# Bidirectional state-space block with gating, residual and final RMS norm

A Trainium2 kernel in Tile, and a series of changes to it. Each change is traced through the code, then its result is given.

The kernel normalizes `x`, transposes it into a high and a low float32r copy (`uh`, `ul`), and projects it on TensorE into gates and into convolved `x0`, `x1`, B and C for eight groups of four heads. For each group `ssd_units` first walks the eight 128-token chunks backward, storing transposed inputs in `xb` and the backward states in `pb`. It then walks them forward, builds the decay matrix in `fb` with ScalarE and VectorE, multiplies it by the C·B product, adds both directions' states, gates and normalizes, and writes `y_d`. Python generators interleave the next group's projection with this work, and the last stage applies `w_out`, adds the residual and normalizes. Tile orders the engines against each other through the slots of the tagged tiles and the semaphores it generates.

## The inputs

The reference program's inputs, by name, type and shape:

~~~text
x: float32 [1, 1024, 1024]
norm_w: float32 [1, 1024]
ssd_w_in: float32 [1, 1024, 6208]
ssd_conv_w: float32 [1, 5, 4096]
ssd_conv_b: float32 [1, 4096]
ssd_dt_bias: float32 [1, 2, 32]
ssd_a_log: float32 [1, 2, 32]
ssd_d: float32 [1, 32]
ssd_norm_w: float32 [1, 2048]
ssd_w_out: float32 [1, 2048, 1024]
pool_w_in: float32 [0, 1024, 4096]
pool_mix_w: float32 [0, 4, 512, 512]
pool_scale: float32 [0, 2048]
pool_w_out: float32 [0, 2048, 1024]
final_norm_w: float32 [1024]
~~~

## The kernel

This version passes the check below.

~~~python
from contextlib import ExitStack
import concourse.bass as bass
import concourse.tile as tile
from concourse import bass_utils, mybir
from concourse.masks import make_identity
from concourse._compat import with_exitstack
F32 = mybir.dt.float32
R32 = mybir.dt.float32r
U32 = mybir.dt.uint32
AF = mybir.ActivationFunctionType
ALU = mybir.AluOpType
P = 128
L = 1024
DM = 1024
DI = 2048
NK = DM // P
NC = L // P
NG = 8
NH = 32
HG = NH // NG
HD = 64
CW = HG * HD
EPS = 1e-6
X0, B0, C0, DT0 = DI, 2 * DI, 2 * DI + 1024, 2 * DI + 2048
@with_exitstack
def kernel_body(
    ctx: ExitStack,
    tc: tile.TileContext,
    x: bass.AP,
    norm_w: bass.AP,
    w_in: bass.AP,
    conv_w: bass.AP,
    conv_b: bass.AP,
    dt_bias: bass.AP,
    a_log: bass.AP,
    ssd_d: bass.AP,
    ssd_norm_w: bass.AP,
    w_out: bass.AP,
    final_norm_w: bass.AP,
    out: bass.AP,
):
    nc = tc.nc
    PSUM = bass.MemoryType.PSUM
    x = x[0]
    w_in = w_in[0].rearrange("(k p) n -> p k n", p=P)
    w_out = w_out[0].rearrange("(k p) n -> p k n", p=P)
    const = ctx.enter_context(tc.tile_pool(name="const", bufs=1))
    dram = ctx.enter_context(tc.tile_pool(name="dram", bufs=1, space=bass.MemoryType.DRAM))
    ps_ip = ctx.enter_context(tc.tile_pool(name="ps_ip", bufs=2, space=PSUM))
    ps_g = ctx.enter_context(tc.tile_pool(name="ps_g", bufs=4, space=PSUM))
    def pst(name):
        return ps_g.tile([P, 512], F32, tag="g", name=name)
    ident = const.tile([P, P], F32, name="ident")
    make_identity(nc, ident)
    trif = const.tile([P, P], F32, name="trif")
    trib = const.tile([P, P], F32, name="trib")
    ones = const.tile([P, P], F32, name="ones")
    nc.vector.memset(ones, 1.0)
    nc.gpsimd.affine_select(out=trif, in_=ones, compare_op=ALU.is_ge, fill=0.0,
                            base=0, pattern=[[1, P]], channel_multiplier=-1)
    nc.gpsimd.affine_select(out=trib, in_=ones, compare_op=ALU.is_ge, fill=0.0,
                            base=0, pattern=[[-1, P]], channel_multiplier=1)
    neghalf = const.tile([P, 1], F32, name="neghalf")
    nc.vector.memset(neghalf, -0.5)
    dbc = const.tile([P, NH], F32, name="dbc")
    prm = const.tile([P, 216], F32, name="prm")
    cfb = const.tile([P, 2, NC, NH], F32, name="cfb")
    ecs = const.tile([P, 2, NC, NH], F32, name="ecs")
    wdt = const.tile([P, 2, NC, NH], F32, name="wdt")
    dcy = const.tile([P, 2, NC, NH], F32, name="dcy")
    dtb = const.tile([P, NC, NH], F32, name="dtb")
    rows_d = dram.tile([2 * NC * NH, P], F32, name="rows_d")
    y_d = dram.tile([L, DI], F32, name="y_d")
    def rstd_of(pool, ss, n, eps, name):
        m = pool.tile([P, 1], F32, tag="m1", name=name + "m")
        nc.vector.tensor_scalar(out=m, in0=ss, scalar1=1.0 / n, scalar2=eps,
                                op0=ALU.mult, op1=ALU.add)
        r = pool.tile([P, 1], F32, tag="r1", name=name + "r")
        nc.gpsimd.tensor_tensor(out=r, in0=m, in1=neghalf, op=ALU.pow)
        return r
    main = ExitStack()
    up = main.enter_context(tc.tile_pool(name="up", bufs=1))
    wp = main.enter_context(tc.tile_pool(name="wp", bufs=3))
    cp = main.enter_context(tc.tile_pool(name="cp", bufs=2))
    sp = main.enter_context(tc.tile_pool(name="sp", bufs=2))
    tp = main.enter_context(tc.tile_pool(name="tp", bufs=4))
    uh = up.tile([P, NK, L], R32, name="uh")
    ul = up.tile([P, NK, L], R32, name="ul")
    def load_split(src, kk, n, name):
        raw = wp.tile([P, kk, n], F32, tag="raw", name=name + "r")
        nc.sync.dma_start(out=raw, in_=src)
        hi = wp.tile([P, kk, n], R32, tag="wh", name=name + "h")
        lo = wp.tile([P, kk, n], R32, tag="wl", name=name + "l")
        nc.scalar.copy(hi, raw)
        nc.vector.tensor_tensor(out=lo, in0=raw, in1=hi.bitcast(F32), op=ALU.subtract)
        return hi, lo
    def load_cm(col, name, n=P):
        return load_split(w_in[:, :, col:col + n], NK, n, name)
    def load_z(g):
        return [load_split(w_in[:, 4 * i:4 * i + 4, g * CW:(g + 1) * CW], 4, CW, f"wz{g}_{i}")
                for i in range(2)]
    nwb = cp.tile([P, DM], F32, tag="xc", name="nwb", bufs=3)
    nc.sync.dma_start(out=nwb, in_=norm_w.partition_broadcast(P))
    wz0 = None
    for t in range(NC):
        xt = cp.tile([P, DM], F32, tag="bt", name=f"xt{t}")
        nc.sync.dma_start(out=xt, in_=x[t * P:(t + 1) * P, :])
        if t == 1:
            wz0 = load_z(0)
        sq = cp.tile([P, DM], F32, tag="th", name=f"sq{t}")
        ss = tp.tile([P, 1], F32, tag="ss", name=f"ss{t}")
        nc.scalar.activation(out=sq, in_=xt, func=AF.Square, accum_out=ss)
        r = rstd_of(tp, ss, DM, EPS, f"x{t}")
        u = cp.tile([P, DM], F32, tag="ct", name=f"u{t}")
        nc.vector.scalar_tensor_tensor(out=u, in0=xt, scalar=r, in1=nwb,
                                       op0=ALU.mult, op1=ALU.mult)
        for q in range(2):
            pu = pst(f"pu{t}_{q}")
            for k in range(4):
                nc.tensor.transpose(out=pu[:, k * P:(k + 1) * P],
                                    in_=u[:, (4 * q + k) * P:(4 * q + k + 1) * P],
                                    identity=ident)
            dh = uh[:, 4 * q:4 * q + 4, t * P:(t + 1) * P]
            dl = ul[:, 4 * q:4 * q + 4, t * P:(t + 1) * P]
            pv = pu.rearrange("p (k t) -> p k t", k=4)
            nc.scalar.copy(dh, pv)
            nc.vector.tensor_tensor(out=dl, in0=pv, in1=dh.bitcast(F32), op=ALU.subtract)
    pr = tp.tile([P, 2, P], F32, tag="pr", name="pr", bufs=1)
    cwr = conv_w[0].rearrange("k (t p) -> (k t) p", p=P)
    nc.sync.dma_start(out=pr[:, 0, :], in_=cwr[0:128])
    nc.sync.dma_start(out=pr[0:32, 1, :], in_=cwr[128:160])
    nc.sync.dma_start(out=pr[32:64, 1, :], in_=conv_b[0].rearrange("(t p) -> t p", p=P))
    nc.sync.dma_start(out=pr[64:80, 1, :], in_=ssd_norm_w[0].rearrange("(t p) -> t p", p=P))
    pp = pst("pp")
    nc.tensor.transpose(out=pp[:, 0:128], in_=pr[:, 0, :], identity=ident)
    nc.tensor.transpose(out=pp[:, 128:208], in_=pr[0:80, 1, :], identity=ident[0:80, 0:80])
    nc.vector.tensor_scalar(out=prm[:, 0:192], in0=pp[:, 0:192], scalar1=0.5, scalar2=None,
                            op0=ALU.mult)
    nc.vector.tensor_copy(prm[:, 192:208], pp[:, 192:208])
    nc.sync.dma_start(out=dbc, in_=ssd_d.partition_broadcast(P))
    dtbias = tp.tile([P, 2, NH], F32, tag="dtbias", name="dtbias", bufs=1)
    nc.sync.dma_start(out=dtbias, in_=dt_bias.rearrange("o d h -> o (d h)").partition_broadcast(P))
    abc = tp.tile([P, 2, NH], F32, tag="abc", name="abc", bufs=1)
    nc.sync.dma_start(out=abc, in_=a_log.rearrange("o d h -> o (d h)").partition_broadcast(P))
    gates = {}
    cms = {}
    def z_unit(g, c, wz):
        pz = pst(f"pz{g}_{c}")
        tok = slice(c * P, (c + 1) * P)
        n = 0
        for k in range(NK):
            hi, lo = wz[k // 4]
            for a, b in ((uh, hi), (uh, lo), (ul, hi)):
                nc.tensor.matmul(pz[:, 0:CW], a[:, k, tok], b[:, k % 4, :],
                                 start=n == 0, stop=n == 3 * NK - 1)
                n += 1
        gt = sp.tile([P, CW], F32, tag="gate", name=f"gate{g}_{c}", bufs=9)
        nc.scalar.activation(out=gt, in_=pz[:, 0:CW], func=AF.Tanh, scale=0.5)
        nc.vector.scalar_tensor_tensor(out=gt, in0=gt, scalar=1.0, in1=pz[:, 0:CW],
                                       op0=ALU.add, op1=ALU.mult)
        gates[g, c] = gt
    def cm_matmul(ps, w, m, half):
        hi, lo = w
        tok = slice(half * 512, (half + 1) * 512)
        n = 0
        for k in range(NK):
            for a, b in ((hi, uh), (hi, ul), (lo, uh)):
                nc.tensor.matmul(ps[0:m, tok], a[:, k, :], b[:, k, tok],
                                 start=n == 0, stop=n == 3 * NK - 1)
                n += 1
    def conv(ps, ct, tag, name):
        def w(k):
            return prm[:, k * 32 + ct:k * 32 + ct + 1]
        acc = cp.tile([P, L], F32, tag=tag, name=name, bufs=3 if tag == "xc" else 2)
        nc.scalar.activation(out=acc, in_=ps, func=AF.Identity, scale=w(2),
                             bias=prm[:, 160 + ct:161 + ct])
        for k in (0, 1, 3, 4):
            s = k - 2
            o = slice(max(0, -s), L - max(0, s))
            i = slice(max(0, s), L - max(0, -s))
            nc.vector.scalar_tensor_tensor(out=acc[:, o], in0=ps[:, i], scalar=w(k),
                                           in1=acc[:, o], op0=ALU.mult, op1=ALU.add)
        th = cp.tile([P, L], F32, tag="th", name=name + "t")
        nc.scalar.activation(out=th, in_=acc, func=AF.Tanh)
        nc.vector.scalar_tensor_tensor(out=acc, in0=th, scalar=1.0, in1=acc,
                                       op0=ALU.add, op1=ALU.mult)
        return acc
    def z_units(g, wz=None):
        if wz is None:
            wz = load_z(g)
        for c in range(NC):
            z_unit(g, c, wz)
            yield
    def cm_units(g, names):
        cols = {"x0": (X0 + g * CW, 2 * g, "xc"), "x1": (X0 + g * CW + P, 2 * g + 1, "xc"),
                "B": (B0 + g * P, 16 + g, "bt"), "C": (C0 + g * P, 24 + g, "ct")}
        for nm in names:
            col, ct, tag = cols[nm]
            w = load_cm(col, f"w{nm}{g}")
            ps = ps_ip.tile([P, L], F32, tag="ip", name=f"ip{nm}{g}")
            cm_matmul(ps, w, P, 0)
            yield
            cm_matmul(ps, w, P, 1)
            cms[g, nm] = conv(ps, ct, tag, f"{nm}_{g}")
            yield
    for _ in z_units(0, wz0):
        pass
    wd = load_cm(DT0, "wdt", 2 * NH)
    psd = ps_ip.tile([P, L], F32, tag="ip", name="psd")
    cm_matmul(psd, wd, 2 * NH, 0)
    cm_matmul(psd, wd, 2 * NH, 1)
    dsb = cp.tile([2 * NH, L], F32, tag="th", name="dsb")
    nc.scalar.copy(dsb, psd[0:2 * NH, :])
    pv = pst("pv")
    for c in range(NC):
        nc.tensor.transpose(out=pv[:, c * 64:(c + 1) * 64], in_=dsb[:, c * P:(c + 1) * P],
                            identity=ident[0:64, 0:64])
    def sm(name, tag):
        return cp.tile([P, 2, NC, NH], F32, tag=tag, name=name, bufs=3 if tag == "xc" else 2)
    FULL = [P, 2, NC, NH]
    v = sm("v", "bt")
    nc.vector.tensor_tensor(out=v, in0=pv.rearrange("p (c d h) -> p d c h", c=NC, d=2),
                            in1=dtbias.unsqueeze(2).broadcast_to(FULL), op=ALU.add)
    e = sm("e", "ct")
    nc.scalar.activation(out=e, in_=v, func=AF.Abs)
    nc.scalar.activation(out=e, in_=e, func=AF.Exp, scale=-1.0)
    s_ = sm("s_", "th")
    nc.vector.tensor_scalar(out=s_, in0=e, scalar1=2.0, scalar2=None, op0=ALU.add)
    nc.vector.reciprocal(out=s_, in_=s_)
    nc.vector.tensor_tensor(out=s_, in0=s_, in1=e, op=ALU.mult)
    q_ = sm("q_", "xc")
    nc.vector.tensor_tensor(out=q_, in0=s_, in1=s_, op=ALU.mult)
    nc.vector.tensor_scalar(out=e, in0=q_, scalar1=1.0 / 17, scalar2=None, op0=ALU.mult)
    for k in range(7, 0, -1):
        nc.vector.scalar_tensor_tensor(out=e, in0=e, scalar=1.0 / (2 * k + 1), in1=q_,
                                       op0=ALU.add, op1=ALU.mult)
    nc.vector.scalar_tensor_tensor(out=e, in0=e, scalar=1.0, in1=s_, op0=ALU.add, op1=ALU.mult)
    nc.vector.tensor_scalar(out=s_, in0=v, scalar1=0.0, scalar2=None, op0=ALU.max)
    dt = sm("dt", "xc")
    nc.vector.scalar_tensor_tensor(out=dt, in0=e, scalar=2.0, in1=s_, op0=ALU.mult, op1=ALU.add)
    nc.vector.tensor_copy(dtb, dt[:, 1])
    far = sm("far", "th")
    nc.vector.tensor_scalar(out=far, in0=v, scalar1=-18.0, scalar2=None, op0=ALU.is_lt)
    nc.vector.tensor_scalar(out=e, in0=dt, scalar1=1e-12, scalar2=None, op0=ALU.max)
    nc.scalar.activation(out=e, in_=e, func=AF.Ln)
    nc.vector.copy_predicated(e, far.bitcast(U32), v)
    nc.scalar.activation(out=abc, in_=abc, func=AF.Exp)
    nc.vector.tensor_scalar(out=abc, in0=abc, scalar1=-1.0, scalar2=None, op0=ALU.mult)
    nc.vector.tensor_tensor(out=dt, in0=dt, in1=abc.unsqueeze(2).broadcast_to(FULL), op=ALU.mult)
    pa = pst("pa")
    pt = pst("pt")
    nc.tensor.matmul(pa[:, 0:256], trif, dt[:, 0], start=True, stop=True)
    nc.tensor.matmul(pa[:, 256:512], trib, dt[:, 1], start=True, stop=True)
    nc.tensor.matmul(pt, ones, dt, start=True, stop=True)
    acs = sm("acs", "bt")
    flat = "p d c h -> p (d c h)"
    acsf = acs.rearrange(flat)
    nc.vector.tensor_copy(acsf, pa)
    nc.scalar.activation(out=ecs.rearrange(flat), in_=pa, func=AF.Exp)
    nc.scalar.activation(out=dcy.rearrange(flat), in_=pt, func=AF.Exp)
    nc.vector.tensor_tensor(out=cfb, in0=e, in1=acs, op=ALU.subtract)
    nc.vector.tensor_tensor(out=wdt.rearrange(flat), in0=pt, in1=cfb.rearrange(flat), op=ALU.add)
    nc.vector.tensor_tensor(out=cfb[:, 1], in0=cfb[:, 1], in1=cfb[:, 0], op=ALU.subtract)
    nc.scalar.activation(out=wdt, in_=wdt, func=AF.Exp)
    par = pst("par")
    for b in range(4):
        nc.tensor.transpose(out=par[:, b * P:(b + 1) * P], in_=acsf[:, b * P:(b + 1) * P],
                            identity=ident)
    rws = cp.tile([P, 4, P], F32, tag="th", name="rws")
    nc.vector.tensor_copy(rws.rearrange("p b l -> p (b l)"), par)
    nc.sync.dma_start(out=rows_d.rearrange("(b p) l -> p b l", p=P), in_=rws)
    rows_v = rows_d.rearrange("(d c h) l -> d c h l", d=2, c=NC)
    def bc4(ap, n):
        return ap.unsqueeze(2).broadcast_to([P, HG, n])
    def h4(ap):
        return ap.rearrange("p (h q) -> p h q", h=HG)
    def hsl(g, h):
        return slice(g * HG + h, g * HG + h + 1)
    def update(g, d, c, prev, ps, name):
        tag, bufs = ("pf", 2) if d == 0 else ("pb", 8)
        st = sp.tile([P, CW], F32, tag=tag, name=name, bufs=bufs)
        if prev is None:
            nc.scalar.copy(st, ps[:, 0:CW])
        else:
            nc.vector.tensor_tensor(out=h4(st), in0=h4(prev),
                                    in1=bc4(dcy[:, d, c, g * HG:(g + 1) * HG], HD), op=ALU.mult)
            nc.vector.tensor_tensor(out=st, in0=st, in1=ps[:, 0:CW], op=ALU.add)
        return st
    def state(g, d, c, xb, name):
        xw = sp.tile([P, CW], F32, tag="xw", name="xw" + name, bufs=2)
        nc.vector.tensor_tensor(out=h4(xw), in0=h4(xb[:, 0:CW]),
                                in1=bc4(wdt[:, d, c, g * HG:(g + 1) * HG], HD), op=ALU.mult)
        ps = pst("s" + name)
        nc.tensor.matmul(ps[:, 0:CW], xb[:, CW:CW + P], xw, start=True, stop=True)
        return ps
    def ssd_units(g):
        xbs, pbs = {}, {NC - 1: None}
        x0, x1, bt, ct = (cms.pop((g, n)) for n in ("x0", "x1", "B", "C"))
        for c in range(NC - 1, -1, -1):
            tok = slice(c * P, (c + 1) * P)
            pxb = pst(f"pxb{g}_{c}")
            for i, src in enumerate((x0, x1, bt)):
                nc.tensor.transpose(out=pxb[:, i * P:(i + 1) * P], in_=src[:, tok], identity=ident)
            xb = sp.tile([P, 3 * P], F32, tag="xb", name=f"xb{g}_{c}", bufs=10)
            nc.scalar.copy(xb, pxb[:, 0:3 * P])
            xbs[c] = xb
            if c > 0:
                ps = state(g, 1, c, xb, f"b{g}_{c}")
                pbs[c - 1] = update(g, 1, c, pbs[c], ps, f"pb{g}_{c - 1}")
            yield
        pf = None
        for c in range(NC):
            tok = slice(c * P, (c + 1) * P)
            xb = xbs.pop(c)
            fb = sp.tile([P, 2, HG, P], F32, tag="fb", name=f"fb{g}_{c}")
            for d in range(2):
                src = rows_v[d, c, g * HG:(g + 1) * HG, :].rearrange("h l -> (h l)")
                nc.sync.dma_start(out=fb[:, d].rearrange("p h l -> p (h l)"),
                                  in_=src.unsqueeze(0).partition_broadcast(P))
            ef = fb[:, 1]
            for h in range(HG):
                nc.scalar.activation(out=ef[:, h], in_=ef[:, h], func=AF.Identity,
                                     bias=cfb[:, 1, c, hsl(g, h)])
            nc.vector.copy_predicated(ef, trif.bitcast(U32).unsqueeze(1).broadcast_to([P, HG, P]),
                                      fb[:, 0])
            for h in range(HG):
                nc.scalar.activation(out=ef[:, h], in_=ef[:, h], func=AF.Exp,
                                     bias=cfb[:, 0, c, hsl(g, h)])
            pcb = pst(f"pcb{g}_{c}")
            nc.tensor.matmul(pcb[:, 0:P], bt[:, tok], ct[:, tok], start=True, stop=True)
            mt = sp.tile([P, HG, P], F32, tag="mt", name=f"mt{g}_{c}")
            nc.vector.tensor_tensor(out=mt, in0=ef,
                                    in1=pcb[:, 0:P].unsqueeze(1).broadcast_to([P, HG, P]),
                                    op=ALU.mult)
            cbd = tp.tile([P, 1], F32, tag="cbd", name=f"cbd{g}_{c}")
            junk = sp.tile([P, CW], F32, tag="junk", name=f"junk{g}_{c}")
            nc.vector.scalar_tensor_tensor(out=junk[:, 0:P], in0=pcb[:, 0:P], scalar=1.0, in1=ident,
                                           op0=ALU.mult, op1=ALU.mult, accum_out=cbd)
            coef = tp.tile([P, HG], F32, tag="coef", name=f"coef{g}_{c}")
            nc.vector.scalar_tensor_tensor(out=coef, in0=dtb[:, c, g * HG:(g + 1) * HG], scalar=cbd,
                                           in1=dbc[:, g * HG:(g + 1) * HG],
                                           op0=ALU.mult, op1=ALU.add)
            pyo = None
            if pf is not None or pbs[c] is not None:
                pyo = pst(f"pyo{g}_{c}")
                for d, st in ((0, pf), (1, pbs[c])):
                    if st is not None:
                        nc.tensor.matmul(pyo[:, d * CW:(d + 1) * CW], ct[:, tok], st,
                                         start=True, stop=True)
            pyd = pst(f"pyd{g}_{c}")
            y = sp.tile([P, CW], F32, tag="y", name=f"y{g}_{c}")
            for h in range(HG):
                cs = slice(h * HD, (h + 1) * HD)
                nc.tensor.matmul(pyd[:, cs], mt[:, h, :], xb[:, cs], start=True, stop=True)
            for h in range(HG):
                cs = slice(h * HD, (h + 1) * HD)
                nc.vector.scalar_tensor_tensor(out=y[:, cs], in0=xb[:, cs], scalar=coef[:, h:h + 1],
                                               in1=pyd[:, cs], op0=ALU.mult, op1=ALU.add)
            for d, st in ((0, pf), (1, pbs[c])):
                if st is None:
                    continue
                yo = sp.tile([P, CW], F32, tag="yo", name=f"yo{d}{g}_{c}")
                for h in range(HG):
                    cs = slice(h * HD, (h + 1) * HD)
                    nc.scalar.activation(out=yo[:, cs], in_=pyo[:, d * CW + h * HD:d * CW + (h + 1) * HD],
                                         func=AF.Copy, scale=ecs[:, d, c, hsl(g, h)])
                nc.vector.tensor_tensor(out=y, in0=y, in1=yo, op=ALU.add)
            if c < NC - 1:
                ps = state(g, 0, c, xb, f"f{g}_{c}")
                pf = update(g, 0, c, pf, ps, f"pf{g}_{c}")
            nc.vector.tensor_tensor(out=y, in0=y, in1=gates.pop((g, c)), op=ALU.mult)
            ss = tp.tile([P, 1], F32, tag="ss", name=f"ys{g}_{c}")
            nc.scalar.activation(out=junk, in_=y, func=AF.Square, accum_out=ss)
            r = rstd_of(tp, ss, CW, 4 * EPS, f"y{g}_{c}")
            nc.scalar.activation(out=y, in_=y, func=AF.Copy, scale=r)
            nc.sync.dma_start(out=y_d[tok, g * CW:(g + 1) * CW], in_=y)
            yield
    for _ in cm_units(0, ("B", "C", "x0", "x1")):
        pass
    for g in range(NG):
        work = ssd_units(g)
        last = g + 1 == NG
        early = iter(()) if last else cm_units(g + 1, ("B", "C", "x0"))
        late = iter(()) if last else cm_units(g + 1, ("x1",))
        zz = iter(()) if last else z_units(g + 1)
        for i in range(2 * NC):
            next(work)
            if i < NC:
                if i % 4:
                    next(early, None)
            else:
                next(zz, None)
                if i % 4 == 1:
                    next(late, None)
        for it in (work, early, late, zz):
            for _ in it:
                pass
    main.close()
    with ExitStack() as es:
        op = es.enter_context(tc.tile_pool(name="op", bufs=1))
        rp = es.enter_context(tc.tile_pool(name="rp", bufs=2))
        NO = DI // P
        fnw = op.tile([P, DM], F32, name="fnw")
        nc.sync.dma_start(out=fnw, in_=final_norm_w.rearrange("(o d) -> o d", o=1).partition_broadcast(P))
        woh = op.tile([P, NO, DM], R32, name="woh")
        wol = op.tile([P, NO, DM], R32, name="wol")
        for k in range(NO):
            raw = rp.tile([P, DM], F32, tag="raw", name=f"wo{k}")
            nc.sync.dma_start(out=raw, in_=w_out[:, k, :])
            sc = prm[:, 192 + k:193 + k]
            nc.scalar.activation(out=woh[:, k, :], in_=raw, func=AF.Copy, scale=sc)
            nc.vector.scalar_tensor_tensor(out=wol[:, k, :], in0=raw, scalar=sc,
                                           in1=woh[:, k, :].bitcast(F32),
                                           op0=ALU.mult, op1=ALU.subtract)
        for t in range(NC):
            tok = slice(t * P, (t + 1) * P)
            yt = rp.tile([P, DI], F32, tag="yt", name=f"yt{t}")
            nc.sync.dma_start(out=yt, in_=y_d[tok, :])
            xt = rp.tile([P, DM], F32, tag="xt", name=f"xr{t}")
            nc.sync.dma_start(out=xt, in_=x[tok, :])
            yh = rp.tile([P, NO, P], R32, tag="yh", name=f"yh{t}", bufs=1)
            yl = rp.tile([P, NO, P], R32, tag="yl", name=f"yl{t}", bufs=1)
            po = ps_ip.tile([P, DM], F32, tag="ip", name=f"po{t}")
            for q in range(4):
                py = pst(f"py{t}_{q}")
                for k in range(4):
                    nc.tensor.transpose(out=py[:, k * P:(k + 1) * P],
                                        in_=yt[:, (4 * q + k) * P:(4 * q + k + 1) * P],
                                        identity=ident)
                pv_ = py.rearrange("p (k t) -> p k t", k=4)
                dh = yh[:, 4 * q:4 * q + 4, :]
                nc.scalar.copy(dh, pv_)
                nc.vector.tensor_tensor(out=yl[:, 4 * q:4 * q + 4, :], in0=pv_,
                                        in1=dh.bitcast(F32), op=ALU.subtract)
            n = 0
            for k in range(NO):
                for a, b in ((yh, woh), (yh, wol), (yl, woh)):
                    for hf in range(2):
                        cs = slice(hf * 512, (hf + 1) * 512)
                        nc.tensor.matmul(po[:, cs], a[:, k, :], b[:, k, cs],
                                         start=n == 0, stop=n == 3 * NO - 1)
                    n += 1
            nc.vector.tensor_tensor(out=xt, in0=po, in1=xt, op=ALU.add)
            sq = rp.tile([P, DM], F32, tag="sq", name=f"osq{t}", bufs=1)
            ss = tpo = rp.tile([P, 1], F32, tag="oss", name=f"oss{t}")
            nc.scalar.activation(out=sq, in_=xt, func=AF.Square, accum_out=ss)
            r = rstd_of(rp, ss, DM, EPS, f"o{t}")
            nc.vector.scalar_tensor_tensor(out=xt, in0=xt, scalar=r, in1=fnw,
                                           op0=ALU.mult, op1=ALU.mult)
            nc.sync.dma_start(out=out[tok, :], in_=xt)
_INS = ["x", "norm_w", "ssd_w_in", "ssd_conv_w", "ssd_conv_b", "ssd_dt_bias", "ssd_a_log", "ssd_d",
        "ssd_norm_w", "ssd_w_out", "final_norm_w"]
_OUTS = [((1024, 1024), "float32")]
def kernel(**inputs):
    import numpy as _np
    import concourse.bacc as _bacc
    import concourse.tile as _tile
    from concourse import mybir as _mybir
    from concourse.bass_utils import run_bass_kernel_spmd as _run
    nc = _bacc.Bacc("TRN2", target_bir_lowering=False, num_devices=1)
    arrays, args = {}, []
    for name in _INS:
        a = _np.ascontiguousarray(inputs[name])
        arrays[f"in_{name}_dram"] = a
        args.append(nc.dram_tensor(f"in_{name}_dram", a.shape, _mybir.dt.from_np(a.dtype),
                                   kind="ExternalInput").ap())
    for i, (shape, dtype) in enumerate(_OUTS):
        dt = _mybir.dt.from_np(_np.dtype(dtype))
        args.append(nc.dram_tensor(f"out_{i}_dram", shape, dt, kind="ExternalOutput").ap())
    with _tile.TileContext(nc) as tc:
        kernel_body(tc, *args)
    r = _run(nc, [arrays], core_ids=[0])
    got = r.results[0]["out_0_dram"]
    return got.reshape(1, 1024, 1024)
~~~

## The check

Each version is built for the chip and then run in the instruction-level simulator with its race detector on. The run must end, and the outputs must be finite and agree with the reference within bounds. A version can fail by a data race (a PSUM bank conflict among them), a semaphore race, a deadlock, NaN or inf, wrong values, a read of memory that it has not written, or a refusal by the build. The simulator fills memory that was never written with NaN and refuses most reads of bytes that still belong to an earlier tile. Tile gives a tile its slot at its first write; tiles of one tag take their slots in the order in which the code first writes them, while other ready work may be reordered; a deadlock over slots is found when the kernel is built.

## Change 1, to the kernel above

~~~diff
--- before.py
+++ after.py
@@ -301,7 +301,7 @@
             pxb = pst(f"pxb{g}_{c}")
             for i, src in enumerate((x0, x1, bt)):
                 nc.tensor.transpose(out=pxb[:, i * P:(i + 1) * P], in_=src[:, tok], identity=ident)
-            xb = sp.tile([P, 3 * P], F32, tag="xb", name=f"xb{g}_{c}", bufs=10)
+            xb = sp.tile([P, 3 * P], F32, tag="xb", name=f"xb{g}_{c}", bufs=12)
             nc.scalar.copy(xb, pxb[:, 0:3 * P])
             xbs[c] = xb
             if c > 0:
~~~

The change raises the slot count of the `xb` tag in pool `sp` from ten to twelve and leaves every instruction as it was. Two things are to be checked: whether all pools open together with `sp` still fit in an SBUF partition, and whether each `xb` tile keeps its slot from the backward loop of `ssd_units` until its last read in the forward loop.

Open together with `sp` are `const` (12 KiB per partition), `up` with `uh` and `ul` (64), `wp` with three tags of three 4 KiB slots (36), `cp` with three `xc` slots and two each of `bt`, `th` and `ct` (36), and `tp` (2.1). The `xb` tag goes from 10 × 1.5 KiB to 12 × 1.5 KiB, which moves `sp` from 54 to 57 KiB. The sum is 207.1 KiB. The Trainium skill's page "SBUF — State Buffer" counts 224 KiB less 16 KiB of descriptor scratch, which leaves 208 KiB, so every pool is placed.

`nc.scalar.copy(xb, pxb[:, 0:3 * P])` writes one tile per chunk from c = 7 down to c = 0, so a group holds eight. Forward step c reads its tile in the `pyd` matmuls, in the `y` operation and, for c < 7, in `state`; the slot frees after all of these. Eight tiles fit in twelve slots. The next group's first four take spare slots, and its other four wait on forward reads that stand earlier in the code and need none of the new tiles. No slot is reused early and no circle forms.

Verdict: it passes the check.

Result: the version passed the check.

## Change 2, on top of change 1

~~~diff
--- before.py
+++ after.py
@@ -62,6 +62,7 @@
                             base=0, pattern=[[-1, P]], channel_multiplier=1)
     neghalf = const.tile([P, 1], F32, name="neghalf")
     nc.vector.memset(neghalf, -0.5)
+    fnw = const.tile([P, DM], F32, name="fnw")
     dbc = const.tile([P, NH], F32, name="dbc")
     prm = const.tile([P, 216], F32, name="prm")
     cfb = const.tile([P, 2, NC, NH], F32, name="cfb")
@@ -99,7 +100,7 @@
     def load_z(g):
         return [load_split(w_in[:, 4 * i:4 * i + 4, g * CW:(g + 1) * CW], 4, CW, f"wz{g}_{i}")
                 for i in range(2)]
-    nwb = cp.tile([P, DM], F32, tag="xc", name="nwb", bufs=3)
+    nwb = cp.tile([P, DM], F32, tag="xc", name="nwb")
     nc.sync.dma_start(out=nwb, in_=norm_w.partition_broadcast(P))
     wz0 = None
     for t in range(NC):
@@ -137,6 +138,7 @@
     nc.vector.tensor_scalar(out=prm[:, 0:192], in0=pp[:, 0:192], scalar1=0.5, scalar2=None,
                             op0=ALU.mult)
     nc.vector.tensor_copy(prm[:, 192:208], pp[:, 192:208])
+    nc.sync.dma_start(out=fnw, in_=final_norm_w.rearrange("(o d) -> o d", o=1).partition_broadcast(P))
     nc.sync.dma_start(out=dbc, in_=ssd_d.partition_broadcast(P))
     dtbias = tp.tile([P, 2, NH], F32, tag="dtbias", name="dtbias", bufs=1)
     nc.sync.dma_start(out=dtbias, in_=dt_bias.rearrange("o d h -> o (d h)").partition_broadcast(P))
@@ -154,7 +156,7 @@
                 nc.tensor.matmul(pz[:, 0:CW], a[:, k, tok], b[:, k % 4, :],
                                  start=n == 0, stop=n == 3 * NK - 1)
                 n += 1
-        gt = sp.tile([P, CW], F32, tag="gate", name=f"gate{g}_{c}", bufs=9)
+        gt = sp.tile([P, CW], F32, tag="gate", name=f"gate{g}_{c}", bufs=10)
         nc.scalar.activation(out=gt, in_=pz[:, 0:CW], func=AF.Tanh, scale=0.5)
         nc.vector.scalar_tensor_tensor(out=gt, in0=gt, scalar=1.0, in1=pz[:, 0:CW],
                                        op0=ALU.add, op1=ALU.mult)
@@ -171,7 +173,7 @@
     def conv(ps, ct, tag, name):
         def w(k):
             return prm[:, k * 32 + ct:k * 32 + ct + 1]
-        acc = cp.tile([P, L], F32, tag=tag, name=name, bufs=3 if tag == "xc" else 2)
+        acc = cp.tile([P, L], F32, tag=tag, name=name)
         nc.scalar.activation(out=acc, in_=ps, func=AF.Identity, scale=w(2),
                              bias=prm[:, 160 + ct:161 + ct])
         for k in (0, 1, 3, 4):
@@ -216,7 +218,7 @@
         nc.tensor.transpose(out=pv[:, c * 64:(c + 1) * 64], in_=dsb[:, c * P:(c + 1) * P],
                             identity=ident[0:64, 0:64])
     def sm(name, tag):
-        return cp.tile([P, 2, NC, NH], F32, tag=tag, name=name, bufs=3 if tag == "xc" else 2)
+        return cp.tile([P, 2, NC, NH], F32, tag=tag, name=name)
     FULL = [P, 2, NC, NH]
     v = sm("v", "bt")
     nc.vector.tensor_tensor(out=v, in0=pv.rearrange("p (c d h) -> p d c h", c=NC, d=2),
@@ -260,7 +262,6 @@
     nc.scalar.activation(out=dcy.rearrange(flat), in_=pt, func=AF.Exp)
     nc.vector.tensor_tensor(out=cfb, in0=e, in1=acs, op=ALU.subtract)
     nc.vector.tensor_tensor(out=wdt.rearrange(flat), in0=pt, in1=cfb.rearrange(flat), op=ALU.add)
-    nc.vector.tensor_tensor(out=cfb[:, 1], in0=cfb[:, 1], in1=cfb[:, 0], op=ALU.subtract)
     nc.scalar.activation(out=wdt, in_=wdt, func=AF.Exp)
     par = pst("par")
     for b in range(4):
@@ -277,14 +278,16 @@
     def hsl(g, h):
         return slice(g * HG + h, g * HG + h + 1)
     def update(g, d, c, prev, ps, name):
-        tag, bufs = ("pf", 2) if d == 0 else ("pb", 8)
+        tag, bufs = ("pf", 2) if d == 0 else ("pb", 9)
         st = sp.tile([P, CW], F32, tag=tag, name=name, bufs=bufs)
         if prev is None:
             nc.scalar.copy(st, ps[:, 0:CW])
         else:
-            nc.vector.tensor_tensor(out=h4(st), in0=h4(prev),
-                                    in1=bc4(dcy[:, d, c, g * HG:(g + 1) * HG], HD), op=ALU.mult)
-            nc.vector.tensor_tensor(out=st, in0=st, in1=ps[:, 0:CW], op=ALU.add)
+            for h in range(HG):
+                cs = slice(h * HD, (h + 1) * HD)
+                nc.vector.scalar_tensor_tensor(out=st[:, cs], in0=prev[:, cs],
+                                               scalar=dcy[:, d, c, hsl(g, h)], in1=ps[:, cs],
+                                               op0=ALU.mult, op1=ALU.add)
         return st
     def state(g, d, c, xb, name):
         xw = sp.tile([P, CW], F32, tag="xw", name="xw" + name, bufs=2)
@@ -359,12 +362,11 @@
             for d, st in ((0, pf), (1, pbs[c])):
                 if st is None:
                     continue
-                yo = sp.tile([P, CW], F32, tag="yo", name=f"yo{d}{g}_{c}")
                 for h in range(HG):
                     cs = slice(h * HD, (h + 1) * HD)
-                    nc.scalar.activation(out=yo[:, cs], in_=pyo[:, d * CW + h * HD:d * CW + (h + 1) * HD],
-                                         func=AF.Copy, scale=ecs[:, d, c, hsl(g, h)])
-                nc.vector.tensor_tensor(out=y, in0=y, in1=yo, op=ALU.add)
+                    nc.vector.scalar_tensor_tensor(
+                        out=y[:, cs], in0=pyo[:, d * CW + h * HD:d * CW + (h + 1) * HD],
+                        scalar=ecs[:, d, c, hsl(g, h)], in1=y[:, cs], op0=ALU.mult, op1=ALU.add)
             if c < NC - 1:
                 ps = state(g, 0, c, xb, f"f{g}_{c}")
                 pf = update(g, 0, c, pf, ps, f"pf{g}_{c}")
@@ -380,28 +382,21 @@
     for g in range(NG):
         work = ssd_units(g)
         last = g + 1 == NG
-        early = iter(()) if last else cm_units(g + 1, ("B", "C", "x0"))
-        late = iter(()) if last else cm_units(g + 1, ("x1",))
+        bc = iter(()) if last else cm_units(g + 1, ("B", "C"))
+        xx = iter(()) if last else cm_units(g + 1, ("x0", "x1"))
         zz = iter(()) if last else z_units(g + 1)
         for i in range(2 * NC):
             next(work)
-            if i < NC:
-                if i % 4:
-                    next(early, None)
-            else:
+            if i >= NC:
                 next(zz, None)
-                if i % 4 == 1:
-                    next(late, None)
-        for it in (work, early, late, zz):
-            for _ in it:
-                pass
+            if i % 2 == 1:
+                next(bc if i < NC else xx, None)
+        next(work, None)
     main.close()
     with ExitStack() as es:
         op = es.enter_context(tc.tile_pool(name="op", bufs=1))
         rp = es.enter_context(tc.tile_pool(name="rp", bufs=2))
         NO = DI // P
-        fnw = op.tile([P, DM], F32, name="fnw")
-        nc.sync.dma_start(out=fnw, in_=final_norm_w.rearrange("(o d) -> o d", o=1).partition_broadcast(P))
         woh = op.tile([P, NO, DM], R32, name="woh")
         wol = op.tile([P, NO, DM], R32, name="wol")
         for k in range(NO):
~~~

The change loads `fnw` early, resizes several tags, drops the `cfb[:, 1]` subtraction, fuses `update` and the `yo` step, and reschedules the projection units. Two things are to be checked: whether the biases added to `ef` before `copy_predicated` and at `Exp` sum to each direction's own coefficient, and whether two `xc` slots suffice for `x0` and `x1` under the new order.

`cfb` is `e` minus `acs`, so per direction it holds ln dt minus the running sum, and `cfb[:, 1]` now keeps the whole backward coefficient. The `Identity` step adds it to `ef`. `copy_predicated` then replaces only entries with column l ≥ partition m, and `Exp` still carries `bias=cfb[:, 0, c, hsl(g, h)]`. The Trainium skill's page "ScalarE: Activation LUTs" gives func(scale * in + bias), so an entry with l < m becomes exp(fb1[l] + cfb1[m] + cfb0[m]).

The surplus contains −acs0[m], a sum of up to 128 positive steps dt·exp(a_log). At l = m − 1 the backward sums cancel to one step, so almost nothing offsets it. fp32 ends near exp(88.7); a head averaging one per step passes that inside the chunk. Chunk 0 of group 0 meets it first, in `fb[:, 1]`.

The `xc` slots hold: the transposes read `x0` and `x1` up to i = 7, and `conv` writes the next pair at i = 11 and i = 15. The infinities in `ef` go on into `mt`.

Verdict: it produces NaN or inf.

Result: the version produced NaN or inf.

~~~text
NonfiniteError: dt.float32@fb0_0_1170_set+768:[[1024, 128], [1, 128]]_acted has 2977 nonfinite elements, 18.170166015625%
~~~

## Change 3, to the kernel above

This one passes the check and is taken as given; a later change starts from it.

~~~diff
--- before.py
+++ after.py
@@ -154,7 +154,7 @@
                 nc.tensor.matmul(pz[:, 0:CW], a[:, k, tok], b[:, k % 4, :],
                                  start=n == 0, stop=n == 3 * NK - 1)
                 n += 1
-        gt = sp.tile([P, CW], F32, tag="gate", name=f"gate{g}_{c}", bufs=9)
+        gt = sp.tile([P, CW], F32, tag="gate", name=f"gate{g}_{c}", bufs=10)
         nc.scalar.activation(out=gt, in_=pz[:, 0:CW], func=AF.Tanh, scale=0.5)
         nc.vector.scalar_tensor_tensor(out=gt, in0=gt, scalar=1.0, in1=pz[:, 0:CW],
                                        op0=ALU.add, op1=ALU.mult)
~~~

## Change 4, on top of change 3

~~~diff
--- before.py
+++ after.py
@@ -62,6 +62,7 @@
                             base=0, pattern=[[-1, P]], channel_multiplier=1)
     neghalf = const.tile([P, 1], F32, name="neghalf")
     nc.vector.memset(neghalf, -0.5)
+    fnw = const.tile([P, DM], F32, name="fnw")
     dbc = const.tile([P, NH], F32, name="dbc")
     prm = const.tile([P, 216], F32, name="prm")
     cfb = const.tile([P, 2, NC, NH], F32, name="cfb")
@@ -99,7 +100,7 @@
     def load_z(g):
         return [load_split(w_in[:, 4 * i:4 * i + 4, g * CW:(g + 1) * CW], 4, CW, f"wz{g}_{i}")
                 for i in range(2)]
-    nwb = cp.tile([P, DM], F32, tag="xc", name="nwb", bufs=3)
+    nwb = cp.tile([P, DM], F32, tag="xc", name="nwb")
     nc.sync.dma_start(out=nwb, in_=norm_w.partition_broadcast(P))
     wz0 = None
     for t in range(NC):
@@ -137,6 +138,7 @@
     nc.vector.tensor_scalar(out=prm[:, 0:192], in0=pp[:, 0:192], scalar1=0.5, scalar2=None,
                             op0=ALU.mult)
     nc.vector.tensor_copy(prm[:, 192:208], pp[:, 192:208])
+    nc.sync.dma_start(out=fnw, in_=final_norm_w.rearrange("(o d) -> o d", o=1).partition_broadcast(P))
     nc.sync.dma_start(out=dbc, in_=ssd_d.partition_broadcast(P))
     dtbias = tp.tile([P, 2, NH], F32, tag="dtbias", name="dtbias", bufs=1)
     nc.sync.dma_start(out=dtbias, in_=dt_bias.rearrange("o d h -> o (d h)").partition_broadcast(P))
@@ -171,7 +173,7 @@
     def conv(ps, ct, tag, name):
         def w(k):
             return prm[:, k * 32 + ct:k * 32 + ct + 1]
-        acc = cp.tile([P, L], F32, tag=tag, name=name, bufs=3 if tag == "xc" else 2)
+        acc = cp.tile([P, L], F32, tag=tag, name=name)
         nc.scalar.activation(out=acc, in_=ps, func=AF.Identity, scale=w(2),
                              bias=prm[:, 160 + ct:161 + ct])
         for k in (0, 1, 3, 4):
@@ -216,7 +218,7 @@
         nc.tensor.transpose(out=pv[:, c * 64:(c + 1) * 64], in_=dsb[:, c * P:(c + 1) * P],
                             identity=ident[0:64, 0:64])
     def sm(name, tag):
-        return cp.tile([P, 2, NC, NH], F32, tag=tag, name=name, bufs=3 if tag == "xc" else 2)
+        return cp.tile([P, 2, NC, NH], F32, tag=tag, name=name)
     FULL = [P, 2, NC, NH]
     v = sm("v", "bt")
     nc.vector.tensor_tensor(out=v, in0=pv.rearrange("p (c d h) -> p d c h", c=NC, d=2),
@@ -260,7 +262,6 @@
     nc.scalar.activation(out=dcy.rearrange(flat), in_=pt, func=AF.Exp)
     nc.vector.tensor_tensor(out=cfb, in0=e, in1=acs, op=ALU.subtract)
     nc.vector.tensor_tensor(out=wdt.rearrange(flat), in0=pt, in1=cfb.rearrange(flat), op=ALU.add)
-    nc.vector.tensor_tensor(out=cfb[:, 1], in0=cfb[:, 1], in1=cfb[:, 0], op=ALU.subtract)
     nc.scalar.activation(out=wdt, in_=wdt, func=AF.Exp)
     par = pst("par")
     for b in range(4):
@@ -277,7 +278,7 @@
     def hsl(g, h):
         return slice(g * HG + h, g * HG + h + 1)
     def update(g, d, c, prev, ps, name):
-        tag, bufs = ("pf", 2) if d == 0 else ("pb", 8)
+        tag, bufs = ("pf", 2) if d == 0 else ("pb", 9)
         st = sp.tile([P, CW], F32, tag=tag, name=name, bufs=bufs)
         if prev is None:
             nc.scalar.copy(st, ps[:, 0:CW])
@@ -317,15 +318,14 @@
                 src = rows_v[d, c, g * HG:(g + 1) * HG, :].rearrange("h l -> (h l)")
                 nc.sync.dma_start(out=fb[:, d].rearrange("p h l -> p (h l)"),
                                   in_=src.unsqueeze(0).partition_broadcast(P))
+            for d in range(2):
+                for h in range(HG):
+                    nc.scalar.activation(out=fb[:, d, h], in_=fb[:, d, h], func=AF.Identity,
+                                         bias=cfb[:, d, c, hsl(g, h)])
+            nc.vector.copy_predicated(fb[:, 1], trif.bitcast(U32).unsqueeze(1).broadcast_to([P, HG, P]),
+                                      fb[:, 0])
             ef = fb[:, 1]
-            for h in range(HG):
-                nc.scalar.activation(out=ef[:, h], in_=ef[:, h], func=AF.Identity,
-                                     bias=cfb[:, 1, c, hsl(g, h)])
-            nc.vector.copy_predicated(ef, trif.bitcast(U32).unsqueeze(1).broadcast_to([P, HG, P]),
-                                      fb[:, 0])
-            for h in range(HG):
-                nc.scalar.activation(out=ef[:, h], in_=ef[:, h], func=AF.Exp,
-                                     bias=cfb[:, 0, c, hsl(g, h)])
+            nc.scalar.activation(out=ef, in_=ef, func=AF.Exp)
             pcb = pst(f"pcb{g}_{c}")
             nc.tensor.matmul(pcb[:, 0:P], bt[:, tok], ct[:, tok], start=True, stop=True)
             mt = sp.tile([P, HG, P], F32, tag="mt", name=f"mt{g}_{c}")
@@ -359,12 +359,11 @@
             for d, st in ((0, pf), (1, pbs[c])):
                 if st is None:
                     continue
-                yo = sp.tile([P, CW], F32, tag="yo", name=f"yo{d}{g}_{c}")
                 for h in range(HG):
                     cs = slice(h * HD, (h + 1) * HD)
-                    nc.scalar.activation(out=yo[:, cs], in_=pyo[:, d * CW + h * HD:d * CW + (h + 1) * HD],
-                                         func=AF.Copy, scale=ecs[:, d, c, hsl(g, h)])
-                nc.vector.tensor_tensor(out=y, in0=y, in1=yo, op=ALU.add)
+                    nc.vector.scalar_tensor_tensor(
+                        out=y[:, cs], in0=pyo[:, d * CW + h * HD:d * CW + (h + 1) * HD],
+                        scalar=ecs[:, d, c, hsl(g, h)], in1=y[:, cs], op0=ALU.mult, op1=ALU.add)
             if c < NC - 1:
                 ps = state(g, 0, c, xb, f"f{g}_{c}")
                 pf = update(g, 0, c, pf, ps, f"pf{g}_{c}")
@@ -380,28 +379,21 @@
     for g in range(NG):
         work = ssd_units(g)
         last = g + 1 == NG
-        early = iter(()) if last else cm_units(g + 1, ("B", "C", "x0"))
-        late = iter(()) if last else cm_units(g + 1, ("x1",))
+        bc = iter(()) if last else cm_units(g + 1, ("B", "C"))
+        xx = iter(()) if last else cm_units(g + 1, ("x0", "x1"))
         zz = iter(()) if last else z_units(g + 1)
         for i in range(2 * NC):
             next(work)
-            if i < NC:
-                if i % 4:
-                    next(early, None)
-            else:
+            if i >= NC:
                 next(zz, None)
-                if i % 4 == 1:
-                    next(late, None)
-        for it in (work, early, late, zz):
-            for _ in it:
-                pass
+            if i % 2 == 1:
+                next(bc if i < NC else xx, None)
+        next(work, None)
     main.close()
     with ExitStack() as es:
         op = es.enter_context(tc.tile_pool(name="op", bufs=1))
         rp = es.enter_context(tc.tile_pool(name="rp", bufs=2))
         NO = DI // P
-        fnw = op.tile([P, DM], F32, name="fnw")
-        nc.sync.dma_start(out=fnw, in_=final_norm_w.rearrange("(o d) -> o d", o=1).partition_broadcast(P))
         woh = op.tile([P, NO, DM], R32, name="woh")
         wol = op.tile([P, NO, DM], R32, name="wol")
         for k in range(NO):
~~~

The change biases both halves of `fb` before the select, drops the `cfb[:, 1]` subtraction, removes `yo`, loads `fnw` early, resizes `xc` and `pb`, and reschedules the projection units. Two things are to be checked: whether `ef` enters `Exp` with exactly its own direction's `cfb` added once, and whether two `xc` slots suffice for `x0` and `x1` across consecutive groups.

For d = 0 and d = 1 the `Identity` loop writes `fb[:, d, h]` plus `cfb[:, d, c, hsl(g, h)]`. `copy_predicated` then copies `fb[:, 0]` into `fb[:, 1]` where `trif` is one, at column l ≥ partition m, and `Exp` runs on `ef` without a bias. With the subtraction gone, `cfb[:, 1]` is the full ln dt − acs. Entries with l ≥ m are fb0[l] + cfb0[m] and the others fb1[l] + cfb1[m], each coefficient once. In both cases acs[l] − acs[m] is at most zero, so the exponent stays bounded by ln dt. The shared `fb` tile makes Tile order the three steps.

`nwb`, `sm` and `conv` all ask for `xc` with the pool's two slots. `q_` and `dt` have their last readers in the setup. The transposes read group g's `x0` and `x1` only in the backward loop, up to i = 7. `xx` advances at i = 9, 11, 13 and 15, so `conv` writes the next `x0` at i = 11 and the next `x1` at i = 15. Two slots therefore serve every group. `bc`, `xx` and `zz` get 4, 4 and 8 calls, one for each of their yields, so every projection is written before the next group pops it. With `const` at 16 KiB, `cp` at 32 and `sp` at 54, the open pools take 204.1 of 208 KiB.

Verdict: it passes the check.

Result: the version passed the check.

## Change 5, on top of change 4

~~~diff
--- before.py
+++ after.py
@@ -283,9 +283,11 @@
         if prev is None:
             nc.scalar.copy(st, ps[:, 0:CW])
         else:
-            nc.vector.tensor_tensor(out=h4(st), in0=h4(prev),
-                                    in1=bc4(dcy[:, d, c, g * HG:(g + 1) * HG], HD), op=ALU.mult)
-            nc.vector.tensor_tensor(out=st, in0=st, in1=ps[:, 0:CW], op=ALU.add)
+            for h in range(HG):
+                cs = slice(h * HD, (h + 1) * HD)
+                nc.vector.scalar_tensor_tensor(out=st[:, cs], in0=prev[:, cs],
+                                               scalar=dcy[:, d, c, hsl(g, h)], in1=ps[:, cs],
+                                               op0=ALU.mult, op1=ALU.add)
         return st
     def state(g, d, c, xb, name):
         xw = sp.tile([P, CW], F32, tag="xw", name="xw" + name, bufs=2)
@@ -302,7 +304,7 @@
             pxb = pst(f"pxb{g}_{c}")
             for i, src in enumerate((x0, x1, bt)):
                 nc.tensor.transpose(out=pxb[:, i * P:(i + 1) * P], in_=src[:, tok], identity=ident)
-            xb = sp.tile([P, 3 * P], F32, tag="xb", name=f"xb{g}_{c}", bufs=10)
+            xb = sp.tile([P, 3 * P], F32, tag="xb", name=f"xb{g}_{c}", bufs=12)
             nc.scalar.copy(xb, pxb[:, 0:3 * P])
             xbs[c] = xb
             if c > 0:
~~~

The change replaces the two tensor operations in `update` with one `scalar_tensor_tensor` per head and raises the `xb` slot count from ten to twelve. Two things are to be checked: whether each head's slice of `st` receives `prev` times that head's `dcy` plus the matching slice of `ps`, and whether the enlarged `sp` pool and the other open pools fit in an SBUF partition.

In `update`, `cs` is columns h·64 to h·64 + 63 and the scalar is `dcy[:, d, c, hsl(g, h)]`, column g·4 + h. The replaced code broadcast the same four columns over 64 elements each through `bc4` and `h4`. The fused form computes `prev[:, cs]` times that column plus `ps[:, cs]`, and h = 0 to 3 covers all 256 columns of `st` once. `prev` is in SBUF and `ps` in PSUM; the Trainium skill's page "PSUM — Partial Sum Buffer" allows one PSUM tensor input per VectorE instruction and does not count a pointer scalar. The four writes land in disjoint slices, and each reader of `st` waits for the writes of the columns it reads.

In the version it starts from, `sp` takes 54 KiB: gate 10, pf 2, pb 9, xw 2, xb 15, fb 8, mt 4, junk 2 and y 2. Twelve `xb` slots of 1.5 KiB make 18, so `sp` becomes 57. With `const` at 16 including `fnw`, `up` 64, `wp` 36, `cp` 32 and `tp` 2.1, the sum is 207.1 KiB of 208. The pools fit, and each group's eight `xb` tiles need no more than twelve slots.

Verdict: it passes the check.

Result: the version passed the check.

## Change 6, on top of change 4

~~~diff
--- before.py
+++ after.py
@@ -262,6 +262,7 @@
     nc.scalar.activation(out=dcy.rearrange(flat), in_=pt, func=AF.Exp)
     nc.vector.tensor_tensor(out=cfb, in0=e, in1=acs, op=ALU.subtract)
     nc.vector.tensor_tensor(out=wdt.rearrange(flat), in0=pt, in1=cfb.rearrange(flat), op=ALU.add)
+    nc.vector.tensor_tensor(out=cfb[:, 1], in0=cfb[:, 1], in1=cfb[:, 0], op=ALU.subtract)
     nc.scalar.activation(out=wdt, in_=wdt, func=AF.Exp)
     par = pst("par")
     for b in range(4):
@@ -278,14 +279,16 @@
     def hsl(g, h):
         return slice(g * HG + h, g * HG + h + 1)
     def update(g, d, c, prev, ps, name):
-        tag, bufs = ("pf", 2) if d == 0 else ("pb", 9)
+        tag, bufs = ("pf", 2) if d == 0 else ("pb", 8)
         st = sp.tile([P, CW], F32, tag=tag, name=name, bufs=bufs)
         if prev is None:
             nc.scalar.copy(st, ps[:, 0:CW])
         else:
-            nc.vector.tensor_tensor(out=h4(st), in0=h4(prev),
-                                    in1=bc4(dcy[:, d, c, g * HG:(g + 1) * HG], HD), op=ALU.mult)
-            nc.vector.tensor_tensor(out=st, in0=st, in1=ps[:, 0:CW], op=ALU.add)
+            for h in range(HG):
+                cs = slice(h * HD, (h + 1) * HD)
+                nc.vector.scalar_tensor_tensor(out=st[:, cs], in0=prev[:, cs],
+                                               scalar=dcy[:, d, c, hsl(g, h)], in1=ps[:, cs],
+                                               op0=ALU.mult, op1=ALU.add)
         return st
     def state(g, d, c, xb, name):
         xw = sp.tile([P, CW], F32, tag="xw", name="xw" + name, bufs=2)
@@ -302,7 +305,7 @@
             pxb = pst(f"pxb{g}_{c}")
             for i, src in enumerate((x0, x1, bt)):
                 nc.tensor.transpose(out=pxb[:, i * P:(i + 1) * P], in_=src[:, tok], identity=ident)
-            xb = sp.tile([P, 3 * P], F32, tag="xb", name=f"xb{g}_{c}", bufs=10)
+            xb = sp.tile([P, 3 * P], F32, tag="xb", name=f"xb{g}_{c}", bufs=12)
             nc.scalar.copy(xb, pxb[:, 0:3 * P])
             xbs[c] = xb
             if c > 0:
~~~

The change subtracts `cfb[:, 0]` from `cfb[:, 1]` after `wdt` is formed, cuts `pb` to eight slots, fuses `update` per head, and gives `xb` twelve slots. Two things are to be checked: whether eight `pb` slots hold every backward state until its read into `pyo`, and whether `fb[:, 1]` plus `cfb[:, 1]` is the full backward exponent when `Exp` reads it.

`update` runs with d = 1 for c = 7 down to 1 and stores `pbs[6]` to `pbs[0]`, seven tiles per group, while `pbs[7]` is None. Each is read by the `pyo` matmul of its forward chunk and, except `pbs[0]`, as `prev` by the following update. Eight slots hold the seven with one spare, and the next group's second state waits only on forward reads that stand earlier in the code. This place holds.

After `wdt` is formed, the new line turns `cfb[:, 1]` into cfb1 − cfb0. The version it starts from adds `cfb[:, d, c, hsl(g, h)]` to `fb[:, d, h]` for both directions, selects, and runs `nc.scalar.activation(out=ef, in_=ef, func=AF.Exp)` with no bias. Entries with l ≥ m come from `fb[:, 0]` plus cfb0 and are right. Entries with l < m get fb1[l] + cfb1[m] − cfb0[m], and nothing adds cfb0 back. Each is off by the finite factor exp(acs0[m]) / dt0[m], which differs per head and source token, so the later RMS norm cannot cancel it. `mt` carries it through `pyd` into `y` in every chunk, and the output is numerically wrong.

Verdict: it gives wrong values.

Result: the version gave wrong values.

~~~text
output 0 (1, 1024, 1024): relative error 6.586e-01 (under 2e-2 is asked for); farthest at (0, 523, 529): 0.586413562297821 for -2.9245765209198
~~~

## Change 7, to the kernel above

~~~diff
--- before.py
+++ after.py
@@ -260,7 +260,6 @@
     nc.scalar.activation(out=dcy.rearrange(flat), in_=pt, func=AF.Exp)
     nc.vector.tensor_tensor(out=cfb, in0=e, in1=acs, op=ALU.subtract)
     nc.vector.tensor_tensor(out=wdt.rearrange(flat), in0=pt, in1=cfb.rearrange(flat), op=ALU.add)
-    nc.vector.tensor_tensor(out=cfb[:, 1], in0=cfb[:, 1], in1=cfb[:, 0], op=ALU.subtract)
     nc.scalar.activation(out=wdt, in_=wdt, func=AF.Exp)
     par = pst("par")
     for b in range(4):
@@ -277,7 +276,7 @@
     def hsl(g, h):
         return slice(g * HG + h, g * HG + h + 1)
     def update(g, d, c, prev, ps, name):
-        tag, bufs = ("pf", 2) if d == 0 else ("pb", 8)
+        tag, bufs = ("pf", 2) if d == 0 else ("pb", 9)
         st = sp.tile([P, CW], F32, tag=tag, name=name, bufs=bufs)
         if prev is None:
             nc.scalar.copy(st, ps[:, 0:CW])
~~~

The change deletes the subtraction of `cfb[:, 0]` from `cfb[:, 1]` in the setup and raises the `pb` slot count from eight to nine. Two things are to be checked: whether the `Identity` and `Exp` biases in `ssd_units` together give backward entries of `ef` exactly the backward coefficient, and whether the pools open together fit in an SBUF partition with the ninth `pb` slot.

`ssd_units` is unchanged: it adds `cfb[:, 1, c, hsl(g, h)]` to `ef[:, h]` by `Identity`, lets `copy_predicated` put `fb[:, 0]` where `trif` is one (column l ≥ partition m), and applies `Exp` with `bias=cfb[:, 0, c, hsl(g, h)]` to the whole tile. The deleted line was what took cfb0 out of `cfb[:, 1]` beforehand. Forward entries still get fb0[l] + cfb0[m]. Backward entries, l < m, now get fb1[l] + cfb1[m] + cfb0[m].

The surplus cfb0[m] is ln dt − acs0[m], where acs0 is the `trif` matmul's running sum of dt·(−exp(a_log)). Its negative climbs with m over the 128 tokens, while beside the diagonal fb1[l] + cfb1[m] contains only one decay step and a logarithm. A head whose steps average one reaches an exponent above 88.7, beyond fp32, inside one chunk. Group 0, chunk 0 is the first `fb` tile so treated, and its `fb[:, 1]` half receives infinities.

The ninth 1 KiB `pb` slot raises `sp` to 55 KiB and the open pools to 205.1 of 208 KiB, so memory is not at issue; the exponent is.

Verdict: it produces NaN or inf.

Result: the version produced NaN or inf.

~~~text
NonfiniteError: dt.float32@fb0_0_1220_set+768:[[1024, 128], [1, 128]]_acted has 2977 nonfinite elements, 18.170166015625%
~~~
